# A change to a kernel

A Trainium2 kernel in raw Bass. Each change is traced through the code before it is run; then its result is given, and at the end why.

## The inputs

From the reference program:

~~~python
D_MODEL = 1024
BATCH = 1
SEQ = 512
DEPTH = 1
NSA_HEADS = 8
NSA_GROUPS = 2
HEADS_PER_GROUP = NSA_HEADS // NSA_GROUPS
HEAD_DIM = 64
NSA_WIDTH = NSA_HEADS * HEAD_DIM
KV_WIDTH = NSA_GROUPS * HEAD_DIM
CMP_BLOCK = 32
CMP_STRIDE = 16
CMP_HIDDEN = 256
SEL_BLOCK = 64
SEL_TOPK = 16
WINDOW = 512
Q_BLOCK = 64
ROPE_THETA = 10000.0
FORCED_SCORE = 1.0e4
NEG = -1.0e30
S5_WIDTH = D_MODEL // 2
S5_GROUP = 16
S5_GROUPS = S5_WIDTH // S5_GROUP
S5_STATE = 64
DT_MIN = 1.0e-3
DT_MAX = 1.0e-1
N_BRANCHES = 2
RMS_EPS = 1.0e-6
D_IN = NSA_WIDTH + 6 * KV_WIDTH + 3 * NSA_HEADS + NSA_WIDTH + 2 * S5_WIDTH + N_BRANCHES * D_MODEL
kernel_name = "hybrid_nsa_s5_gated_block"
~~~

The reference program's inputs, by name, type and shape:

~~~text
x: float32 [1, 512, 1024]
norm_g: float32 [1, 1024]
w_in: float32 [1, 1024, 4888]
cmp_pos_k: float32 [1, 32, 64]
cmp_pos_v: float32 [1, 32, 64]
cmp_w1_k: float32 [1, 2048, 256]
cmp_w2_k: float32 [1, 256, 64]
cmp_w1_v: float32 [1, 2048, 256]
cmp_w2_v: float32 [1, 256, 64]
s5_lam_re: float32 [1, 32, 64]
s5_lam_im: float32 [1, 32, 64]
s5_log_dt: float32 [1, 32]
s5_b_re: float32 [1, 32, 64, 16]
s5_b_im: float32 [1, 32, 64, 16]
s5_c_re: float32 [1, 32, 16, 64]
s5_c_im: float32 [1, 32, 16, 64]
s5_d: float32 [1, 512]
w_glu: float32 [1, 512, 512]
b_glu: float32 [1, 512]
w_proj_nsa: float32 [1, 512, 1024]
w_proj_s5: float32 [1, 512, 1024]
w_out: float32 [1, 1024, 1024]
final_g: float32 [1024]
~~~

## The kernel

This version passes the check below. Parts that the changes do not touch are left out, as marked.

~~~python
from contextlib import ExitStack
import concourse.bass as bass
from concourse import mybir
F32 = mybir.dt.float32
F32R = mybir.dt.float32r
ALU = mybir.AluOpType
ACT = mybir.ActivationFunctionType
AX_X = mybir.AxisListType.X
P = 128
T, D = 512, 1024
NT = T // P
KT = D // P
HEADS, GROUPS, DH = 8, 2, 64
HPG = HEADS // GROUPS
NC = 32
S5W = 512
SG, SC, SN = 32, 16, 64
CH = 4
NCH = T // CH
RUN, NRUN = 8, NCH // 8
RUN2 = 4
GP = SG // 2
EPS = 1.0e-6
BIG = 1.0e30
TWO_PI = 6.283185307179586
MAGIC = 12582912.0
PI_A, PI_B = 6.28125, 0.0019340515136718750
PI_C = TWO_PI - PI_A - PI_B
COL = dict(q=0, kc=512, vc=640, ksl=768, vsl=896, kwi=1024, vwi=1152, gl=1280, gn=1304, u=1816, gs=2328,
           mga=2840, mgb=3864)
VAL_N = 2 * P + 3 * HEADS
B_SHIFTS = 4
B_LENGTH = P * SC - (B_SHIFTS - 1)
NRAW, NSPLIT = 3, 2
BLK = 1024
def weight_blocks():
    b = [(f"u{t}", 1) for t in range(4)] + [(f"q{t}", 1) for t in range(4)]
    b += [(n, 1) for n in ("ksl", "kwi", "kc", "vc", "val0", "val1", "val2", "gs0", "gs1")]
    b += [(n, 1) for n in ("gs2", "gs3", "gn0", "gn1", "gn2", "glu0", "gn3", "glu1")]
    for dp in range(4):
        parts = [(f"pb{dp}", 1), (f"mgb{2 * dp}", 1), (f"mgb{2 * dp + 1}", 1)]
        b += parts[1:] + parts[:1] if dp == 0 else parts
        b += [(f"pa{dp}", 1), (f"mga{2 * dp}", 1), (f"mga{2 * dp + 1}", 1)]
    b += [(f"wa{n}", 1) for n in range(4)]
    b += [(f"wo{q}_{h}", 1) for q in (2, 3) for h in range(2)]
    return b
O_LOW_AHEAD = ["gn3", "glu1"]
F_LOW_AFTER = ["gn3", "glu1", "mgb0", "mgb1"]
O_LOW_AFTER = ["mgb0", "pb0"]
def tiles_at(step, steps):
    n = NT // len(steps)
    k = steps.index(step)
    return range(n * k, n * k + n)
TILE_SETS = ((3,), (0, 1), (2,))
def attention_steps():
    return [(r, b, tiles) for r in range(HPG) for b in range(2) for tiles in TILE_SETS]
def width(tiles):
    return sum(P * (i + 1) for i in tiles)
def tile_offsets(tiles):
    return [(i, width(tiles[:k])) for k, i in enumerate(tiles)]
VAL_KT = [(0, 3), (3, 6), (6, 8)]
FILL = dict(gn1=(0, 4), gn2=(6, 9), glu0=(12, 13), glu1=(15, 16), gn3=(18, 20), glu2=(22, 23), glu3=(24, 25),
            MB0=(26, 27))
FILL_BANK = dict(glu3=0, MB0=1)
def fill_pieces():
    at = {}
    for job, (s0, s1) in FILL.items():
        n = 4 if job[:3] == "glu" else KT
        cuts = [n * k // (s1 - s0 + 1) for k in range(s1 - s0 + 2)]
        for k in range(s1 - s0 + 1):
            at[s0 + k] = (job, cuts[k], cuts[k + 1])
    return at
D_TERM_AT, GELU_AT, Z_SPLIT_AT = (5, 6), (7,), (8, 9)
BOTH_COPIES = (4, 5, 6)
LAG = 3
LOW_BEHIND = dict(gn3=11, glu1=16, mgb0=20)
O_LOW_BEHIND = (10, 15, 21)
F_LOW_BEHIND = (13, 17, 23)
def bank_plan():
    uses, reads, jobs = [0] * 8, [0] * 8, {}
    def use(job, bank, nreads=1, nfills=1):
        before = reads[bank]
        uses[bank] += nfills
        reads[bank] += nreads
        jobs[job] = (bank, before, uses[bank], reads[bank])
    ring = [0]
    def pj(job, nreads=1, banks=tuple(range(8))):
        use(job, banks[ring[0] % len(banks)], nreads)
        ring[0] += 1
    use("G", 0)
    for kt in range(KT):
        use(f"xT{kt}", kt)
    use("u0", 0)
    use("PAR", 1)
    use("B", 2, 4)
    for t, b in ((1, 1), (2, 0)):
        use(f"u{t}", b)
    for r in range(2):
        use(f"CT{r}", 3 + r, 3)
    use("u3", 1)
    use("q0", 3, 2)
    use("q1", 4, 2)
    use("WT0", 0)
    use("WT1", 1)
    use("q2", 2, 2)
    use("WT2", 0)
    use("WT3", 1)
    use("KR", 6)
    use("q3", 3, 2)
    for m, b in enumerate((4, 0, 1, 2)):
        use(f"S{m}", b, 1 + m % 2)
    use("ksl", 6)
    for m, b in enumerate((4, 0, 1, 2)):
        use(f"S{4 + m}", b, 1 + m % 2)
    use("kwi", 3)
    use("kc", 4, 8)
    use("vc", 2, 8)
    for i, b in enumerate((0, 1, 3, 4)):
        use(f"V{i}", b, 2)
    use("H", 2, 2)
# ... lines 121 to 126 left out
    use("VCMP", 1, 4)
    for m, b in enumerate((2, 3)):
        use(f"SCC{m}", b, 2)
    use("gn0", 4)
    for m in range(8):
        use(f"Y{m}", (0, 5, 6, 7)[m % 4])
    for g, b in enumerate((4, 5)):
        use(f"PET{g}", b)
    steps = attention_steps()
    NS = len(steps)
    for s in range(NS + LAG + 1):
        w = s - LAG
        if s < NS:
            for g in range(GROUPS):
                use(f"S{g}_{s}", 2 * (s % 2) + g, len(steps[s][2]))
        if 0 <= w < NS:
            for g in range(GROUPS):
# ... lines 144 to 146 left out
        for job in FILL:
# ... lines 148 to 162 left out
def build_program(nc, a, out):
# ... lines 164 to 172 left out
    NS = len(steps)
    pieces = fill_pieces()
    rows_before = [2 * sum(len(t) for _, _, t in steps[:s]) for s in range(NS + 1)]
    J = bank_plan()
    ctx = ExitStack()
    with ctx:
        def sb(name, shape, dt=F32):
            return ctx.enter_context(nc.sbuf_tensor(name, shape, dt))
        def shared(name, size, *sets):
            made = {}
            for tensors in sets:
                with ExitStack() as once:
                    for n, shape, dt in tensors:
                        made[n] = once.enter_context(nc.sbuf_tensor(n, shape, dt))
            sb(name, [P, size])
            return made
        hT_hi = sb("hT_hi", [P, KT, T], F32R)
        hT_lo = sb("hT_lo", [P, KT, T], F32R)
# ... lines 191 to 247 left out
        def sg_nsa(t):
            return (tmp[:, 2, :], tmp[:, 3, :], sg_third[:, :])[t % 3]
# ... lines 250 to 272 left out
        g_in = sb("g_in", [P, KT])
# ... lines 274 to 278 left out
        bank = [ctx.enter_context(nc.psum_tensor(f"bank{i}", [P, 512], F32)) for i in range(8)]
# ... lines 280 to 284 left out
        def power_table(tile, n):
            first, count = table_at[n]
            return tile[:, first:first + 2 * count * GP].rearrange("p (r k q) -> p r k q", r=2, k=count)
# ... lines 288 to 290 left out
        def sem(name):
            return ctx.enter_context(nc.semaphore(name))
# ... lines 293 to 298 left out
        hi_done, lo_done, part_used = (sem(n) for n in ("w_hi_done", "w_lo_done", "w_part_used"))
        first_low = sem("first_low_half")
        ssq_done, half_var_done, sqrt_done, xs_done, hhi_done = (sem(n) for n in (
            "ssq_done", "half_variance_done", "sqrt_done", "x_scaled", "hT_hi_done"))
# ... lines 303 to 327 left out
        u_scr = nc.dram_tensor("u_scratch", (S5W, CH, NCH), F32, kind="Internal").ap()
        y_scr = nc.dram_tensor("y_scratch", (S5W, CH, NCH), F32, kind="Internal").ap()
        w4 = W[:, :, :, :].rearrange("p (q r) e c -> p r q e c", r=2)
        def bk(job):
            return bank[J[job][0]]
        def open_bank(eng, job):
            b, before, _, _ = J[job]
            if before:
                eng.wait_ge(drained[b], before)
        def fill(ins, job):
            ins.then_inc(filled[J[job][0]], 1)
        def wait_fill(eng, job):
            b, _, fills, _ = J[job]
            eng.wait_ge(filled[b], fills)
        def drain(ins, job):
            ins.then_inc(drained[J[job][0]], 1)
        def wait_copied(eng, job):
            b, before, _, _ = J[job]
            eng.wait_ge(drained[b], before + 1)
        def wait_drained(eng, job):
            b, _, _, reads = J[job]
            eng.wait_ge(drained[b], reads)
# ... lines 350 to 368 left out
        def wait_used(eng, name):
            if last_job(name) is None:
                eng.wait_ge(part_used, part_at[name])
            else:
                wait_fill(eng, last_job(name))
# ... lines 374 to 377 left out
        def slot(name):
            return split_at[name] % NSPLIT
# ... lines 380 to 401 left out
        def view(buf, s, dims):
            return buf[:, s, 0:dims[0] * dims[1]].rearrange("p (k n) -> p k n", n=dims[1])
        def wdims(name):
            return block_source(name)[1]
        def split_views(name):
            dims = wdims(name)
            if name == "wo3_1":
                return [f[:, 0:2, :].rearrange("p a t -> p (a t)").rearrange("p (k n) -> p k n", n=dims[1]) for f in (f_hi, f_lo)]
            return [view(w, slot(name), dims) for w in (w_hi, w_lo)]
# ... lines 411 to 413 left out
        def _(sp):
            for i in range(NT):
                sp.dma_start(x_sb[:, i, :], a["x"][0, P * i:P * i + P, :]).then_inc(x_in[i], 16)
            def u_to_scratch():
                for t in range(4):
                    wait_drained(sp, f"u{t}")
                    sp.dma_start(u_scr[P * t:P * t + P], u_perm[:, t]).then_inc(u_out, 16)
            def u_from_scratch():
                sp.wait_ge(u_out, 64)
                by_pos = u_scr.rearrange("(q r c) s k -> r s c q k", r=2, c=SC)
                for par in range(2):
                    for e in range(CH):
                        row = SN * par + SC * e
                        sp.dma_start(U_sh[row:row + SC], by_pos[par, CH - 1 - e]).then_inc(u_in, 16)
            def y_through_scratch():
                for m in range(8):
                    wait_drained(sp, f"Y{m}")
                by_pos = y_scr.rearrange("(q r c) s k -> r s c q k", r=2, c=SC)
                for par in range(2):
                    for j in range(CH):
                        for h in range(2):
                            row = SN * (par if h == 0 else 1 - par) + SC * j
                            gps = slice(GP // 2 * h, GP // 2 * h + GP // 2)
                            sp.dma_start(by_pos[par, j][:, gps], Y_sb[row:row + SC, gps]).then_inc(y_out, 16)
                sp.wait_ge(y_out, 16 * 4 * CH)
                sp.dma_start(yT[:, :, :], y_scr.rearrange("(t p) s k -> p t (s k)", p=P)).then_inc(y_in, 16)
            def compression_weights(i):
                if i == 0:
                    wait_fill(sp, f"xT{KT - 1}")
                elif i == 1:
                    wait_fill(sp, "KR")
                else:
                    sp.wait_ge(compressed, i - 1)
                for r, n in enumerate("kv"):
                    w = a["cmp_w1_" + n][0].rearrange("(kt p) n -> p kt n", p=P)[:, 4 * i:4 * i + 4, :]
                    sp.dma_start((w1_even, w1_odd)[i % 2][:, r], w).then_inc(w1_in[i % 2], 16)
            def shifted_lags():
                wait_drained(sp, "KR")
                sp.wait_ge(lags_zero, 1)
                for j in range(CH):
                    down = SC * (CH - 1 - j)
                    for first, last in ((0, SN), (SN, P)) if down else ((0, P),):
                        sp.dma_start(lags[first + down:last, j], KR[first:last - down]).then_inc(lags_in, 16)
            def load(dst, src, s):
                sp.dma_start(dst, src).then_inc(s, 16)
# ... lines 459 to 471 left out
            def c_loads():
                for r, n in enumerate(("s5_c_re", "s5_c_im")):
                    load(c_nat[:, r], a[n][0].rearrange("g c p -> (g c) p").rearrange("(t q) p -> q t p", q=P), c_in)
            def const_loads():
                load(causal[:, :], a["causal"], consts_in)
                load(cmask[:, :, :, :], a["cmask"], consts_in)
                for r, n in enumerate("kv"):
                    load(w2[:, r], a["cmp_w2_" + n][0].rearrange("(h p) d -> p h d", p=P), cmp_in)
            for k, (name, split) in enumerate(blocks):
# ... lines 481 to 488 left out
                if k >= NRAW:
                    if k == NRAW:
                        sp.wait_ge(first_low, 1)
                    before, was_split = blocks[k - NRAW]
                    if was_split:
                        sp.wait_ge(lo_done, split_at[before] + 1)
                    else:
                        wait_used(sp, before)
# ... lines 497 to 536 left out
        def _(pl):
            def rates_and_zeros():
                pl.wait_ge(dt_row_in, 16)
                nc.gpsimd.tensor_copy(par_rows[0:GP, 2, :].rearrange("p (r n) -> p r n", r=2),
                                      dt_in[0:GP, :].unsqueeze(2).broadcast_to((GP, 2, SN))).then_inc(dt_spread, 1)
                nc.gpsimd.memset(flat_k[:, :, :, NC - 1:NC], 0.0).then_inc(flat_zero, 1)
                nc.gpsimd.memset(kcT[:, :, :], 0.0).then_inc(kc_zero, 1)
                nc.gpsimd.memset(flat_v[:, :, :, NC - 1:NC], 0.0).then_inc(flat_zero, 1)
            def behind_normalise(s):
                pl.wait_ge(p_done, rows_before[s + 1])
            def low_part(lo, whole, hi, tiles, ready, signal):
                pl.wait_ge(ready, tiles[-1] + 1)
                for t in tiles:
                    nc.gpsimd.tensor_tensor(lo[:, t, :], whole[:, t, :], hi[:, t, :].bitcast(F32),
                                            ALU.subtract).then_inc(signal, 1)
            def key_low(b):
                pl.wait_ge(khi_done, b + 1)
                nc.gpsimd.tensor_tensor(kr_lo[:, b, :], kr[:, b, :], k_hi[b][:, :].bitcast(F32),
                                        ALU.subtract).then_inc(k_split, 1)
            def query_low(n, s=None):
                pl.wait_ge(qhi_done, n + 1)
                if s is not None:
                    behind_normalise(s)
                nc.gpsimd.tensor_tensor(qr_lo[:, n, :], qr[:, n, :], q_hi[n].bitcast(F32),
                                        ALU.subtract).then_inc(q_split, 1)
# ... lines 562 to 579 left out
            for j, name in enumerate(split_names):
                if j == 0:
                    pl.wait_ge(first_low, 1)
                pl.wait_ge(hi_done, j + 1)
                if name == "glu0":
# ... lines 585 to 597 left out
                if j == 0:
                    hi, lo, whole = (v[:, KT // 2:KT] for v in (hi, lo, whole))
                nc.gpsimd.tensor_tensor(lo, whole, hi.bitcast(F32), ALU.subtract).then_inc(lo_done, 1)
                if j == 0:
                    rates_and_zeros()
# ... lines 603 to 633 left out
        def _(ac):
            ac.dma_start(ident[:, :], a["ident"]).then_inc(ident_in, 16)
            ac.dma_start(hid[0:KT, 0].rearrange("p h n -> p (h n)"), a["norm_g"][0].rearrange("(k p) -> k p", p=P)).then_inc(g_row_in, 16)
            def split_hi(j):
                name = split_names[j]
                dims, k = wdims(name), block_at[name]
                ac.wait_ge(raw_full[k % NRAW], raw_count[name])
                if name == "wo3_1":
                    wait_fill(ac, "B7")
                elif j >= NSPLIT:
                    wait_used(ac, split_names[j - NSPLIT])
                nc.scalar.activation(split_views(name)[0], view(raw, k % NRAW, dims), ACT.Copy)\
                    .then_inc(hi_done, 1)
            def after(name):
                if split_at[name] + NSPLIT < len(split_names):
                    split_hi(split_at[name] + NSPLIT)
            def evacuate(job, dst, src, func=ACT.Copy, **kw):
                wait_fill(ac, job)
                drain(nc.scalar.activation(dst, src, func, **kw), job)
            ac.wait_ge(ident_in, 16)
            nc.scalar.activation(rms[:, 5, 0:2], ident[:, 0:2], ACT.Sqrt)
            def square(i):
                ac.wait_ge(x_in[i], 16)
                junk = (qr, qn)[i // 2][:, 2 * (i % 2):2 * (i % 2) + 2, :].rearrange("p a b -> p (a b)")
                nc.scalar.activation(junk, x_sb[:, i, :], ACT.Square, accum_out=rms[:, 0, i:i + 1]).then_inc(ssq_done, 1)
            def root(i0, i1):
                ac.wait_ge(ssq_done, i1)
                nc.scalar.activation(rms[:, 2, i0:i1], rms[:, 0, i0:i1], ACT.Sqrt, scale=1.0 / D, bias=eps_col[:, 0:1])\
                    .then_inc(sqrt_done, 1)
            square(0)
            square(1)
            ac.wait_ge(eps_set, 1)
            root(0, 2)
            evacuate("G", g_in[:, :], bk("G")[:, 0:KT])
            square(2)
            root(2, 3)
            square(3)
            root(3, 4)
            split_hi(0)
            wait_drained(ac, "G")
            for kt in range(KT):
                wait_fill(ac, f"xT{kt}")
                nc.scalar.activation(hT_hi[:, kt, :], bk(f"xT{kt}")[:, :], ACT.Copy, scale=g_in[:, kt:kt + 1])\
                    .then_inc(hhi_done, 1)
            split_hi(1)
            wait_drained(ac, "PAR")
            nc.scalar.activation(s5p[:, 0, :], pcol[:, 2 * GP:3 * GP], ACT.Exp).then_inc(s5_dt, 1)
            def evacuate_u(t):
                evacuate(f"u{t}", u_perm[:, t].rearrange("p s (j m) -> p s j m", m=NRUN),
                         bk(f"u{t}")[:, :].rearrange("p (m j s) -> p s j m", s=CH, j=RUN))
                after(f"u{t}")
            evacuate_u(0)
            ac.wait_ge(s5_arg, 1)
            nc.scalar.activation(s5p[:, 3, :], s5p[:, 1, :], ACT.Exp).then_inc(s5_act, 1)
            nc.scalar.activation(s5p[:, 4, :], s5p[:, 2, :], ACT.Sin).then_inc(s5_act, 1)
            nc.scalar.activation(s5p[:, 5, :], s5p[:, 2, :], ACT.Sin, scale=0.5).then_inc(s5_act, 1)
            for t in range(1, 4):
                evacuate_u(t)
            ac.wait_ge(bb_built, 2)
            for ri in range(2):
                for par in range(2):
                    nc.scalar.activation(w4[SN * ri:SN * ri + SN, par, :, 0, :], bb[SN * par:SN * par + SN, ri], ACT.Copy)\
                        .then_inc(w_first, 1)
            def swap_halves(job, dst, at, scale):
                to = 32 * (at ^ 1)
                nc.scalar.activation(dst[to:to + 32], bk(job)[32 * at:32 * at + 32, :], ACT.Copy, scale=scale)\
                    .then_inc(halves_swapped, 1)
            def copy_out(job, swap, scale):
                wait_fill(ac, job)
                for at in range(2):
                    swap_halves(job, swap, at, scale)
                after(job)
                for at in range(2, 4):
                    swap_halves(job, swap, at, scale)
            def query(r):
                copy_out(f"q{r}", q_swap[:, r, :], -0.125)
                evacuate(f"q{r}", qn[:, r, :], bk(f"q{r}")[:, :], scale=-0.125)
            def lag_weights(m):
                evacuate(f"WT{m}", WT[:, 4 * m:4 * m + 4, :].rearrange("p a b -> p (a b)"), bk(f"WT{m}")[:, :])
            def states(m):
                ri, quarter = m % 2, m // 2
                into = X[:, ri, 4 * quarter:4 * quarter + 4, 1:RUN + 1, :].rearrange("p q j m -> p q (j m)")
                src = bk(f"S{m}")[:, :].rearrange("p (q k) -> p q k", k=NCH)
                if ri == 0:
                    evacuate(f"S{m}", into, src)
                else:
                    for par in range(2):
                        evacuate(f"S{m}", into[SN * par:SN * par + SN], src[SN * (1 - par):SN * (1 - par) + SN])
            query(0)
            ac.wait_ge(rope_in, 16)
            ac.wait_ge(w_built, 8)
            nc.scalar.activation(sin_ps[:, :], rope[:, 2, :], ACT.Copy).then_inc(sin_set, 1)
            query(1)
            for m in (0, 1):
# ... lines 728 to 741 left out
            for k in range(2):
                lag = slice(2 * k, 2 * k + 2)
                nc.scalar.activation(TT[:, :, lag, :].rearrange("p g j c -> p j g c"), lags[:, lag], ACT.Copy).then_inc(tt_built, 1)
            after("vc")
            after("val0")
# ... lines 747 to 753 left out
            def gate_s5(t):
                evacuate(f"gs{t}", sg_s5[:, t, :], bk(f"gs{t}")[:, :], ACT.Silu)
                after(f"gs{t}")
# ... lines 757 to 766 left out
            def query_hi(r):
                nc.scalar.activation(q_hi[r], qr[:, r, :], ACT.Copy).then_inc(qhi_done, 1)
            wait_fill(ac, "VCMP")
            for b in range(2):
                nc.scalar.activation(k_hi[b][:, :], kr[:, b, :], ACT.Copy).then_inc(khi_done, 1)
            ac.wait_ge(qr_done, HPG)
            ac.wait_ge(pool_carry, 8)
            query_hi(0)
            gate_s5(3)
            def cmp_exp(m):
                ac.wait_ge(cs_done, m + 1)
                e = e_cmp[:, 2 * m:2 * m + 2]
                nc.scalar.activation(e, e, ACT.Exp, scale=-1.0).then_inc(ce_done, 1)
            def copy_y(m):
                gp = GP // 2 * (m % 2) + m // 2 * 2
                evacuate(f"Y{m}", Y_sb[:, gp:gp + 2, :].rearrange("p a b -> p (a b)"), bk(f"Y{m}")[:, 0:2 * NCH])
            tanh_user = [None]
            def tanh_free(user):
                if tanh_user[0]:
                    wait_drained(ac, tanh_user[0])
                tanh_user[0] = user
            def fill_part(job):
                kind, t = job[:-1], int(job[-1])
                wait_fill(ac, job)
                tanh_free(job)
                bias = half_bias[:, t:t + 1] if kind == "glu" else 0.0
                nc.scalar.activation(tmp[:, 0, :], bk(job)[:, :], ACT.Tanh, scale=0.5, bias=bias).then_inc(th_done, 1)
                if kind != "glu":
                    after(job)
                elif t % 2:
                    after(f"glu{t // 2}")
            def copy_probs(w):
                n = width(steps[w][2])
                if w >= 2:
                    ac.wait_ge(pv_done, 2 * (w - 1))
                evacuate(f"PT1_{w}", probT[:, 2 * (w % 2) + 1, 0:n], bk(f"PT1_{w}")[:, 0:n])
# ... lines 803 to 839 left out
            for dp in range(4):
                for kind, user in (("MB", "B"), ("MA", "A")):
                    for d in (2 * dp, 2 * dp + 1):
# ... lines 843 to 848 left out
                        tanh_free(f"{user}{d}")
                        drain(nc.scalar.activation(tmp[:, 0, :], bk(f"{kind}{d}")[:, :], ACT.Tanh, scale=0.5), f"{kind}{d}")
                        if not gate_first:
                            after(f"mg{user.lower()}{d}")
                        elif d % 2:
                            after("pb0")
            nc.scalar.activation(rms[:, 5, 2:4], ident[:, 0:2], ACT.Sqrt)
            def square(n, i, cols):
                junk = (qr, z)[n % 2][:, i, 0:cols.stop - cols.start]
                nc.scalar.activation(junk, r_sb[:, i, cols], ACT.Square, accum_out=ssq4[:, i, n:n + 1]).then_inc(fin_sq, 1)
            for n in range(4):
                after(f"wa{n}")
            for i in range(NT):
                ac.wait_ge(r_done, i + 1)
                square(0, i, slice(0, 512))
            after("wo2_0")
            after("wo2_1")
            for i in range(NT):
                ac.wait_ge(r_done, NT + 1 + i // 2)
                square(1, i, slice(512, 768))
            for i in range(NT):
                ac.wait_ge(r_done, NT + 3 + i)
                square(2, i, slice(768, 1024))
                ac.wait_ge(fin_sq, 2 * NT + i + 1)
                ac.wait_ge(part_done, 1)
                nc.scalar.activation(rms[:, 2, i:i + 1], ssq4[:, i, 2:3], ACT.Sqrt, scale=1.0 / D, bias=fin_part[:, 0, i:i + 1])\
                    .then_inc(fin_sqrt, 1)
                ac.wait_ge(root_done, i + 1)
                ac.wait_ge(rg_done, 2)
                nc.scalar.activation(r_sb[:, i, 0:512], r_sb[:, i, 0:512], ACT.Copy, scale=rms[:, 3, i:i + 1])\
                    .then_inc(y_ready[i], 1)
            ac.wait_ge(y_ready[NT - 1], 1)
            ac.dma_start(out[0, T - P:T, 0:512], r_sb[:, NT - 1, 0:512]).then_inc(stored, 16)
        @block.tensor
        def _(pe):
            def mm3(dst, w, x, first, last):
                nc.tensor.matmul(dst, w[0], x[1], start=first, stop=False, skip_group_check=True)
                nc.tensor.matmul(dst, w[1], x[0], start=False, stop=False, skip_group_check=True)
                return nc.tensor.matmul(dst, w[0], x[0], start=False, stop=last, skip_group_check=True)
            def weights(name):
                pe.wait_ge(lo_done, split_at[name] + 1)
                return split_views(name)
            def hT(kt, cols=slice(0, T)):
                return hT_hi[:, kt, cols], hT_lo[:, kt, cols]
            def channel_major(job, name, kts=(0, KT)):
                w = weights(name)
                if kts[0] == 0:
                    open_bank(pe, job)
                for kt in range(*kts):
                    ins = mm3(bk(job)[:, :], [v[:, kt, :] for v in w], hT(kt), kt == 0, kt == KT - 1)
                    if kt == KT - 1:
                        fill(ins, job)
            def half_block(job, name, x, cols, kts=(0, 4)):
                w = weights(name)
                if kts[0] == 0:
                    open_bank(pe, job)
                for kt in range(*kts):
                    ins = mm3(bk(job)[:, :], [v[:, kt, cols:cols + P] for v in w], [v[:, kt, :] for v in x], kt == 0, kt == 3)
                if kts[1] == 4:
                    fill(ins, job)
            def four_transposes(job, sources):
                open_bank(pe, job)
                for n, src in enumerate(sources):
                    ins = nc.tensor.transpose(bk(job)[:, P * n:P * n + P], src, ident[:, :])
                fill(ins, job)
            pe.wait_ge(ident_in, 16)
            pe.wait_ge(g_row_in, 16)
            fill(nc.tensor.transpose(bk("G")[:, 0:KT], hid[0:KT, 0].rearrange("p h n -> p (h n)"), ident[0:KT, 0:KT]), "G")
            for n in range(20):
                nc.tensor.transpose(bank[7][:, 0:P], ident[:, :], ident[:, :])
            open_bank(pe, "xT0")
            for i in range(NT):
                pe.wait_ge(xs_done, i + 1)
                for kt in range(KT):
                    ins = nc.tensor.transpose(bk(f"xT{kt}")[:, P * i:P * i + P], x_sb[:, i, P * kt:P * kt + P], ident[:, :])
                    if i == NT - 1:
                        fill(ins, f"xT{kt}")
            def first_products():
                w_h, w_l = split_views("u0")
                x_h, x_l = hT_hi, hT_lo
                dst = bk("u0")[:, :]
                wait_drained(pe, "xT0")
                pe.wait_ge(first_low, 1)
                for kt in range(KT + 1):
                    if kt < KT:
                        pe.wait_ge(hhi_done, kt + 1)
                        if kt == KT // 2:
                            pe.wait_ge(lo_done, 1)
                        nc.tensor.matmul(dst, w_h[:, kt, :], x_h[:, kt, :], start=(kt == 0), stop=False, skip_group_check=True)
                        nc.tensor.matmul(dst, w_l[:, kt, :], x_h[:, kt, :], start=False, stop=False, skip_group_check=True)
                    if kt > 0:
                        wait_drained(pe, f"xT{kt - 1}")
                        ins = nc.tensor.matmul(dst, w_h[:, kt - 1, :], x_l[:, kt - 1, :], start=False, stop=(kt == KT),
                                               skip_group_check=True)
                fill(ins, "u0")
            first_products()
            pe.wait_ge(rows_in, 16 * 6)
            pe.wait_ge(dt_spread, 1)
            open_bank(pe, "PAR")
            for n in range(7):
                rows_n, c = (GP, GP * n) if n < 5 else (4, 5 * GP + 4 * (n - 5))
                ins = nc.tensor.transpose(bk("PAR")[:, c:c + rows_n], par_rows[0:rows_n, n, :], ident[0:rows_n, 0:rows_n])
            fill(ins, "PAR")
            pe.wait_ge(b_in, 16 * 2 * B_SHIFTS)
            open_bank(pe, "B")
            n = B_SHIFTS * GP
            for r in range(2):
                for c in range(0, SC, B_SHIFTS):
                    at = GP * (SC * r + c)
                    chans = b_rows[0:n, r, :].rearrange("q (p c) -> q p c", c=SC)[:, :, c]
                    ins = nc.tensor.transpose(bk("B")[:, at:at + n], chans, ident[0:n, 0:n])
            fill(ins, "B")
            channel_major("u1", "u1")
            channel_major("u2", "u2")
            pe.wait_ge(c_in, 16 * 2)
            for r in range(2):
                open_bank(pe, f"CT{r}")
                for t in range(4):
                    ins = nc.tensor.transpose(bk(f"CT{r}")[0:SN, P * t:P * t + P], c_nat[:, r, t, :], ident[:, :])
                fill(ins, f"CT{r}")
            for n in ("u3", "q0", "q1"):
                channel_major(n, n)
            def lag_weights(m):
                four_transposes(f"WT{m}", [W[:, 2 * gp:2 * gp + 2].rearrange("p g e c -> p (g e c)")
                                           for gp in range(4 * m, 4 * m + 4)])
            pe.wait_ge(w_built, 8)
            pe.wait_ge(w_first, 4)
            for m in (0, 1):
                lag_weights(m)
            channel_major("q2", "q2")
            for m in (2, 3):
                lag_weights(m)
# ... lines 981 to 983 left out
            for g in range(SG):
                gp, par = g // 2, g % 2
                ins = nc.tensor.matmul(bk("KR")[SN * par:SN * par + SN, SC * gp:SC * gp + SC],
                                       W[:, g].rearrange("p e c -> p (e c)"), CS[:, g, :], start=True, stop=True,
                                       skip_group_check=True)
            fill(ins, "KR")
            channel_major("q3", "q3")
            def states(quarter):
                for ri in range(2):
                    open_bank(pe, f"S{2 * quarter + ri}")
                for k in range(4):
                    gp = 4 * quarter + k
                    for ri in range(2):
                        for par in range(2):
                            rows = slice(SN * par, SN * par + SN)
                            to = SN * (par if ri == 0 else 1 - par)
                            ins = nc.tensor.matmul(bk(f"S{2 * quarter + ri}")[to:to + SN, NCH * k:NCH * k + NCH],
# ... lines 1001 to 1120 left out
            def turned_compressed():
                pe.wait_ge(cm_done, 1)
                for g in range(GROUPS):
                    four_transposes(f"PET{g}", [e_cmp[:, i, HPG * g:HPG * g + HPG, :].rearrange("p h c -> p (h c)")
                                                for i in range(NT)])
                wait_drained(pe, "VCMP")
# ... lines 1127 to 1143 left out
            def blocks_of(tiles):
                return [(kt, [(i, c) for i, c in tile_offsets(tiles) if i >= kt]) for kt in range(tiles[-1] + 1)]
            def transposes(w):
                tiles = steps[w][2]
                for g in range(GROUPS):
                    job = f"PT{g}_{w}"
                    pe.wait_ge(p_done, rows_before[w] + len(tiles) * (g + 1))
                    open_bank(pe, job)
                    col = 0
# ... lines 1153 to 1220 left out
            def merged(kt, i):
                return [v[:, kt, P * i:P * i + P] for v in (m_hi, m_lo)]
# ... lines 1223 to 1236 left out
            for h in range(2):
                w = weights(f"wo2_{h}")
                for m in range(2):
# ... lines 1240 to 1247 left out
                    if h == 1:
                        fill(ins, job)
                if h == 0:
                    ins.then_inc(part_used, 1)
            w = weights("wo3_0"), weights("wo3_1")
            pe.wait_ge(r_done, NT)
            for i in range(NT):
                open_bank(pe, f"W3_{i}")
                for kt in range(KT):
                    ins = mm3(bk(f"W3_{i}")[:, 0:256], merged(kt, i), [v[:, kt % 4, :] for v in w[kt // 4]], kt == 0, kt == KT - 1)
                fill(ins, f"W3_{i}")
        @block.vector
        def _(ve):
            V = nc.vector
            chain = [0]
            def link(ins):
                chain[0] += 1
                ins.then_inc(dve, 1)
                ve.wait_ge(dve, chain[0])
            def tt(o, x, y, op):
                link(V.tensor_tensor(o, x, y, op))
            def ts(o, x, s1, s2, op0, op1=None):
                link(V.tensor_scalar(o, x, s1, s2, op0, op1) if op1 is not None else V.tensor_scalar(o, x, s1, None, op0))
            def stt(o, x, s, y, op0, op1):
                link(V.scalar_tensor_tensor(out=o, in0=x, scalar=s, in1=y, op0=op0, op1=op1))
            MUL, ADD, SUB = ALU.mult, ALU.add, ALU.subtract
            V.memset(eps_col[:, :], EPS).then_inc(eps_set, 1)
            def inverse_root(signal_sqrt, count, i0, i1, signal, signal_count):
                half, root, inv, t = (rms[:, n, i0:i1] for n in (1, 2, 3, 4))
                ve.wait_ge(signal_sqrt, count)
                link(V.reciprocal(inv, root))
                if i1 - i0 == 1:
                    stt(t, inv, half, inv, MUL, MUL)
                else:
                    tt(t, inv, inv, MUL)
                    tt(t, t, half, MUL)
                V.scalar_tensor_tensor(out=inv, in0=t, scalar=1.5, in1=inv, op0=ADD, op1=MUL).then_inc(signal, 1)
                ve.wait_ge(signal, signal_count)
            for k, (i0, i1) in enumerate(((0, 2), (2, 3), (3, 4))):
                ve.wait_ge(ssq_done, i1)
                V.tensor_scalar(rms[:, 1, i0:i1], rms[:, 0, i0:i1], -0.5 / D, -0.5 * EPS, MUL, ADD).then_inc(half_var_done, 1)
                ve.wait_ge(half_var_done, k + 1)
                inverse_root(sqrt_done, k + 1, i0, i1, inv_done, k + 1)
                for i in range(i0, i1):
                    V.tensor_scalar(x_sb[:, i, :], x_sb[:, i, :], rms[:, 3, i:i + 1], None, MUL).then_inc(xs_done, 1)
            ve.wait_ge(hi_done, 1)
            whole = view(raw, 0, wdims("u0"))
            V.tensor_tensor(split_views("u0")[1][:, 0:KT // 2], whole[:, 0:KT // 2], split_views("u0")[0][:, 0:KT // 2].bitcast(F32), SUB)\
                .then_inc(first_low, 1)
            wait_drained(ve, "G")
            for kt in range(KT):
                ve.wait_ge(hhi_done, kt + 1)
                drain(V.scalar_tensor_tensor(out=hT_lo[:, kt, :], in0=bk(f"xT{kt}")[:, :], scalar=g_in[:, kt:kt + 1],
                                             in1=hT_hi[:, kt, :].bitcast(F32), op0=MUL, op1=SUB), f"xT{kt}")
            wait_fill(ve, "PAR")
            drain(V.tensor_copy(pcol[:, :], bk("PAR")[:, 0:88]), "PAR")
            wait_drained(ve, "PAR")
            row = lambda n: s5p[:, n - 3, :] if n > 2 else pcol[:, GP * n:GP * n + GP]
            LRE, LIM, DT, MRE, ARG, MAG, SIN, SINH, N, ARE, AIM, DEN, AM1, ZRE, ZIM, T1, T2 = (
                row(n) for n in (0, 1, 3, 4, 5, 6, 7, 8, 9, 10, 11, 12, 13, 14, 15, 16, 17))
            ve.wait_ge(s5_dt, 1)
            tt(MRE, LRE, DT, MUL)
            tt(ARG, LIM, DT, MUL)
            ts(N, ARG, 1.0 / TWO_PI, MAGIC, MUL, ADD)
            ts(N, N, MAGIC, None, SUB)
            stt(ARG, N, -PI_A, ARG, MUL, ADD)
            stt(ARG, N, -PI_B, ARG, MUL, ADD)
            stt(ARG, N, -PI_C, ARG, MUL, ADD)
            V.tensor_scalar(ARG, ARG, 3.1415925, -3.1415925, ALU.min, ALU.max).then_inc(s5_arg, 1)
            ve.wait_ge(s5_act, 3)
            tt(T1, SINH, SINH, MUL)
            ts(T1, T1, -2.0, 1.0, MUL, ADD)
            tt(ARE, MAG, T1, MUL)
            tt(AIM, MAG, SIN, MUL)
            tt(T1, LRE, LRE, MUL)
# ... lines 1323 to 1331 left out
            tt(T2, AM1, LIM, MUL)
            tt(T1, T1, T2, SUB)
            tt(ZIM, T1, DEN, MUL)
            def per_channel(v):
                return v.unsqueeze(2).broadcast_to((P, GP, SC))
            ta, tb = (t[:, 0:GP * SC].rearrange("p (q c) -> p q c", q=GP) for t in (pb_sb, sx_a))
            wait_fill(ve, "B")
            b_re, b_im = (bk("B")[:, GP * SC * r:GP * SC * (r + 1)].rearrange("p (c q) -> p q c", q=GP) for r in range(2))
            for o, (z0, z1), op in ((bb[:, 0], (ZRE, ZIM), SUB), (bb[:, 1], (ZIM, ZRE), ADD)):
                drain(V.tensor_tensor(ta, b_re, per_channel(z0), MUL), "B")
                ins = V.tensor_tensor(tb, b_im, per_channel(z1), MUL)
                drain(ins, "B")
                ve.wait_ge(drained[J["B"][0]], J["B"][1] + (2 if op is SUB else 4))
                V.tensor_tensor(o, ta, tb, op).then_inc(bb_built, 1)
                ve.wait_ge(bb_built, 1 if op is SUB else 2)
            def powers(dst, base_re, base_im, count):
                link(V.tensor_copy(dst[:, 0, 0], base_re))
                link(V.tensor_copy(dst[:, 1, 0], base_im))
                n = 1
                while n < count:
                    by_re, by_im = pwt[:, 0, :, 0:n], pwt[:, 1, :, 0:n]
                    fr, fi = (dst[:, r, n - 1].unsqueeze(1).unsqueeze(1).broadcast_to((P, 2, n, GP)) for r in range(2))
                    tt(by_re, dst[:, :, 0:n], fr, MUL)
                    tt(by_im, dst[:, :, 0:n], fi, MUL)
                    tt(dst[:, 0, n:2 * n], by_re[:, 0], by_im[:, 1], SUB)
                    tt(dst[:, 1, n:2 * n], by_im[:, 0], by_re[:, 1], ADD)
                    n *= 2
            powers(pw_sb, ARE, AIM, CH)
            link(V.tensor_copy(pw[:, :, :, :], pw_sb[:, :, :, :]))
            def products(table, n, re, im, cross, qs):
                shape = (P, GP // 2, n, SC)
                size = GP // 2 * n * SC
                pr, pi = (table[:, r, 0:n, qs].rearrange("p k q -> p q k").unsqueeze(3).broadcast_to(shape) for r in range(2))
                xr, xi = (v[:, qs].unsqueeze(2).broadcast_to(shape) for v in (re, im))
                pa, pb = (t[:, 0:size].rearrange("p (q k c) -> p q k c", q=GP // 2, k=n) for t in (sx_a, pb_sb))
                link(V.tensor_tensor(pa, pr, xi if cross else xr, MUL))
                link(V.tensor_tensor(pb, pi, xr if cross else xi, MUL))
                return pa, pb
# ... lines 1370 to 1378 left out
            for ri in range(2):
                for h, qs in enumerate(halves):
                    pa, pb = products(pw, CH - 1, bb[:, 0], bb[:, 1], ri == 1, qs)
                    for par in range(2):
                        rows = slice(SN * par, SN * par + SN)
                        V.tensor_tensor(w4[SN * ri:SN * ri + SN, par, qs, 1:CH, :], pa[rows], pb[rows],
                                        ADD if ri else SUB).then_inc(w_built, 1)
                    ve.wait_ge(w_built, 4 * ri + 2 * h + 2)
            def build_e(cross, h):
                pa, pb = products(pw_sb, CH, CT[:, 0], CT[:, 1], cross, halves[h])
                V.tensor_tensor(E[int(cross)][:, halves[h]], pa, pb, SUB if cross else ADD).then_inc(e_built, 1)
                ve.wait_ge(e_built, 2 * int(cross) + h + 1)
            ve.wait_ge(rope_in, 16)
            def rotate(n, job, dst, swap, sine, cos, done, count):
                wait_fill(ve, job)
                ve.wait_ge(halves_swapped, 4 * (n + 1))
                tt(sx_a[:, :], swap, sine, MUL)
                if n < HPG:
                    wait_copied(ve, job)
                drain(V.tensor_tensor(dst, bk(job)[:, :], cos, MUL), job)
                wait_drained(ve, job)
                V.tensor_tensor(dst, dst, sx_a[:, :], ADD).then_inc(done, 1)
                ve.wait_ge(done, count)
            def rotate_q(r):
                rotate(r, f"q{r}", qr[:, r, :], q_swap[:, r, :], sin_ps[:, :], rope[:, 0, :], qr_done, r + 1)
            def rotate_k(b, sine):
                rotate(HPG + b, ("ksl", "kwi")[b], kr[:, b, :], k_swap[:, b, :], sine, rope[:, 1, :], kr_done, b + 1)
            def flatten(r):
                job, flat = (("kc", flat_k), ("vc", flat_v))[r]
                wait_fill(ve, job)
                for jp in range(2):
                    to = slice(DH * jp, DH * jp + DH)
                    for g in range(GROUPS):
                        src = bk(job)[DH * g:DH * g + DH, :].rearrange("p (n k j) -> p j k n", k=8, j=2)
                        for kh in range(2):
                            ins = V.tensor_tensor(flat[to, 8 * kh:8 * kh + 8, g, 0:NC - 1], src[:, jp, :, kh:kh + NC - 1],
                                                  pos[to, r, 8 * kh:8 * kh + 8].unsqueeze(2).broadcast_to((DH, 8, NC - 1)),
                                                  ADD)
                            drain(ins, job)
# ... lines 1418 to 1434 left out
            def per_group(v, width):
                return v.unsqueeze(1).unsqueeze(3).broadcast_to((P, 2, GP, width))
            def step(dst, src, power, width):
                n = 2 * GP * width
                ta, tb = (t[:, 0:n].rearrange("p (r b c) -> p r b c", r=2, b=GP) for t in (sx_a, sx_b))
                tt(ta, src, per_group(power[0], width), MUL)
                tt(tb, src, per_group(power[1], width), MUL)
                tt(dst, dst, ta, ADD)
                tt(dst[:, 0], dst[:, 0], tb[:, 1], SUB)
                tt(dst[:, 1], dst[:, 1], tb[:, 0], ADD)
# ... lines 1445 to 1457 left out
            def run_step(j):
                step(X[:, :, :, j, :], X[:, :, :, j - 1, :], (pw[:, 0, CH - 1], pw[:, 1, CH - 1]), NRUN)
# ... lines 1460 to 1489 left out
            for m in range(2):
# ... lines 1491 to 1500 left out
                link(V.tensor_reduce(low, e, AX_X, ALU.min))
                V.tensor_tensor(e, e, low.unsqueeze(3).broadcast_to((P, 2, HEADS, NC)), SUB).then_inc(cs_done, 1)
            for i in range(NT):
                wait_drained(ve, f"V{i}")
# ... lines 1505 to 1538 left out
            def gate_pair(c):
                job = f"O{c}"
                ve.wait_ge(pv_done, 12 * (c + 1))
                wait_drained(ve, f"gn{c}")
                if c > 0:
                    ve.wait_ge(oT_split, c)
                drain(V.tensor_tensor(tmp[:, 1, :], bk(job)[:, :], sg_nsa(c), MUL), job)
            def pair_high(c):
                wait_drained(ve, f"O{c}")
                V.tensor_copy(oT_hi[:, c, :], tmp[:, 1, :]).then_inc(ohi_done, 1)
# ... lines 1549 to 1553 left out
            def masked(s, g):
                job = f"S{g}_{s}"
                wait_fill(ve, job)
                for k, (i, c) in enumerate(tile_offsets(steps[s][2])):
                    n = P * (i + 1)
                    drain(V.tensor_tensor_reduce(prob[:, s % 4, g, c:c + n], bk(job)[:, c:c + n], causal[:, T - n:T], 1.0,
                                                 3.0e38, ADD, ALU.min, nmax[:, s % 4, g, k:k + 1]), job)
            def copy_probs(w):
                n = width(steps[w][2])
                wait_fill(ve, f"PT0_{w}")
                if w >= 2:
                    ve.wait_ge(pv_done, 2 * (w - 1))
                drain(V.tensor_copy(probT[:, 2 * (w % 2), 0:n], bk(f"PT0_{w}")[:, 0:n]), f"PT0_{w}")
                if w in BOTH_COPIES:
                    wait_fill(ve, f"PT1_{w}")
                    drain(V.tensor_copy(probT[:, 2 * (w % 2) + 1, 0:n], bk(f"PT1_{w}")[:, 0:n]), f"PT1_{w}")
            def normalise(s):
                r, b, tiles = steps[s]
                ve.wait_ge(e_done, rows_before[s + 1])
                n = len(tiles)
                link(V.reciprocal(coef[:, s % 4, :, 0:n], den[:, s % 4, :, 0:n]))
                for g in range(GROUPS):
                    for k, (i, c) in enumerate(tile_offsets(tiles)):
                        pi = prob[:, s % 4, g, c:c + P * (i + 1)]
                        V.tensor_scalar(pi, pi, coef[:, s % 4, g, k:k + 1], gate[:, i, HPG * g + r, 1 + b:2 + b], MUL, MUL)\
                         .then_inc(p_done, 1)
# ... lines 1580 to 1611 left out
            for dp in range(4):
# ... lines 1613 to 1617 left out
                for d in (2 * dp, 2 * dp + 1):
# ... lines 1619 to 1625 left out
                    link(V.tensor_copy(m_hi[:, d, :], tmp[:, 3, :]))
                    V.tensor_tensor(m_lo[:, d, :], tmp[:, 3, :], m_hi[:, d, :].bitcast(F32), SUB).then_inc(m_split, 1)
                    ve.wait_ge(m_split, d + 1)
            ve.wait_ge(x_again, 16)
            ve.wait_ge(gfin_in, 16)
            def residual(job, tiles, cols):
                wait_fill(ve, job)
                n, width = tiles.stop - tiles.start, cols.stop - cols.start
                r2 = r_sb[:, tiles, cols]
                V.scalar_tensor_tensor(out=r2, in0=bk(job)[:, 0:n * width].rearrange("p (i c) -> p i c", i=n), scalar=0.125,
                                       in1=r2, op0=MUL, op1=ADD).then_inc(r_done, 1)
            def times_gain(tiles, cols):
                r = r_sb[:, tiles, cols]
                n, width = tiles.stop - tiles.start, cols.stop - cols.start
                V.tensor_tensor(r, r, gfin[:, cols].unsqueeze(1).broadcast_to((P, n, width)), MUL).then_inc(rg_done, 1)
            for i in range(NT):
                residual(f"WA{i}", slice(i, i + 1), slice(0, 512))
# ... lines 1643 to 1664 left out
def shape_constants():
# ... lines 1666 to 1671 left out
    cos2, sin2 = np.tile(cos, (4, 1)), np.tile(np.concatenate([-sin, sin]), (2, 1))
# ... lines 1673 to 1681 left out
_INS = ["x", "norm_g", "w_in", "cmp_pos_k", "cmp_pos_v", "cmp_w1_k", "cmp_w2_k", "cmp_w1_v", "cmp_w2_v", "s5_lam_re",
        "s5_lam_im", "s5_log_dt", "s5_b_re", "s5_b_im", "s5_c_re", "s5_c_im", "s5_d", "w_glu", "b_glu", "w_proj_nsa",
        "w_proj_s5", "w_out", "final_g"]
def kernel(**inputs):
# ... lines 1686 to 1691 left out
    for name, v in given.items():
        v = np.ascontiguousarray(v)
        arrays[f"in_{name}"] = v
        args[name] = nc.dram_tensor(f"in_{name}", v.shape, mybir.dt.from_np(v.dtype), kind="ExternalInput").ap()
    out = nc.dram_tensor("out_0", (1, T, D), F32, kind="ExternalOutput").ap()
# ... lines 1697 to 1700 left out
~~~

## The check

Each version is built for the chip and then run in the instruction-level simulator with its race detector on. The run must end, and the outputs must be finite and agree with the reference within bounds. A version can fail by a data race, a semaphore race, a deadlock, NaN or inf, wrong values, a read of memory that it has not written, or a refusal by the build. The simulator fills memory that was never written with NaN and refuses most reads of bytes that still belong to an earlier tile.

## Change 1, to the kernel above

~~~diff
--- before.py
+++ after.py
@@ -70,6 +70,8 @@
         for k in range(s1 - s0 + 1):
             at[s0 + k] = (job, cuts[k], cuts[k + 1])
     return at
+def halves_first(kt):
+    return (slice(0, T // 2), slice(T // 2, T)) if kt == 0 else (slice(0, T),)
 D_TERM_AT, GELU_AT, Z_SPLIT_AT = (5, 6), (7,), (8, 9)
 BOTH_COPIES = (4, 5, 6)
 LAG = 3
@@ -89,7 +91,7 @@
         ring[0] += 1
     use("G", 0)
     for kt in range(KT):
-        use(f"xT{kt}", kt)
+        use(f"xT{kt}", kt, len(halves_first(kt)))
     use("u0", 0)
     use("PAR", 1)
     use("B", 2, 4)
@@ -673,8 +675,9 @@
             wait_drained(ac, "G")
             for kt in range(KT):
                 wait_fill(ac, f"xT{kt}")
-                nc.scalar.activation(hT_hi[:, kt, :], bk(f"xT{kt}")[:, :], ACT.Copy, scale=g_in[:, kt:kt + 1])\
-                    .then_inc(hhi_done, 1)
+                for cols in halves_first(kt):
+                    nc.scalar.activation(hT_hi[:, kt, cols], bk(f"xT{kt}")[:, cols], ACT.Copy, scale=g_in[:, kt:kt + 1])\
+                        .then_inc(hhi_done, 1)
             split_hi(1)
             wait_drained(ac, "PAR")
             nc.scalar.activation(s5p[:, 0, :], pcol[:, 2 * GP:3 * GP], ACT.Exp).then_inc(s5_dt, 1)
@@ -890,11 +893,13 @@
                 return split_views(name)
             def hT(kt, cols=slice(0, T)):
                 return hT_hi[:, kt, cols], hT_lo[:, kt, cols]
-            def channel_major(job, name, kts=(0, KT)):
+            def channel_major(job, name, wait_hT=False, kts=(0, KT)):
                 w = weights(name)
                 if kts[0] == 0:
                     open_bank(pe, job)
                 for kt in range(*kts):
+                    if wait_hT:
+                        wait_drained(pe, f"xT{kt}")
                     ins = mm3(bk(job)[:, :], [v[:, kt, :] for v in w], hT(kt), kt == 0, kt == KT - 1)
                     if kt == KT - 1:
                         fill(ins, job)
@@ -923,25 +928,8 @@
                     ins = nc.tensor.transpose(bk(f"xT{kt}")[:, P * i:P * i + P], x_sb[:, i, P * kt:P * kt + P], ident[:, :])
                     if i == NT - 1:
                         fill(ins, f"xT{kt}")
-            def first_products():
-                w_h, w_l = split_views("u0")
-                x_h, x_l = hT_hi, hT_lo
-                dst = bk("u0")[:, :]
-                wait_drained(pe, "xT0")
-                pe.wait_ge(first_low, 1)
-                for kt in range(KT + 1):
-                    if kt < KT:
-                        pe.wait_ge(hhi_done, kt + 1)
-                        if kt == KT // 2:
-                            pe.wait_ge(lo_done, 1)
-                        nc.tensor.matmul(dst, w_h[:, kt, :], x_h[:, kt, :], start=(kt == 0), stop=False, skip_group_check=True)
-                        nc.tensor.matmul(dst, w_l[:, kt, :], x_h[:, kt, :], start=False, stop=False, skip_group_check=True)
-                    if kt > 0:
-                        wait_drained(pe, f"xT{kt - 1}")
-                        ins = nc.tensor.matmul(dst, w_h[:, kt - 1, :], x_l[:, kt - 1, :], start=False, stop=(kt == KT),
-                                               skip_group_check=True)
-                fill(ins, "u0")
-            first_products()
+            pe.wait_ge(first_low, 1)
+            channel_major("u0", "u0", wait_hT=True)
             pe.wait_ge(rows_in, 16 * 6)
             pe.wait_ge(dt_spread, 1)
             open_bank(pe, "PAR")
@@ -1296,9 +1284,10 @@
                 .then_inc(first_low, 1)
             wait_drained(ve, "G")
             for kt in range(KT):
-                ve.wait_ge(hhi_done, kt + 1)
-                drain(V.scalar_tensor_tensor(out=hT_lo[:, kt, :], in0=bk(f"xT{kt}")[:, :], scalar=g_in[:, kt:kt + 1],
-                                             in1=hT_hi[:, kt, :].bitcast(F32), op0=MUL, op1=SUB), f"xT{kt}")
+                for n, cols in enumerate(halves_first(kt)):
+                    ve.wait_ge(hhi_done, 1 + n if kt == 0 else kt + 2)
+                    drain(V.scalar_tensor_tensor(out=hT_lo[:, kt, cols], in0=bk(f"xT{kt}")[:, cols], scalar=g_in[:, kt:kt + 1],
+                                                 in1=hT_hi[:, kt, cols].bitcast(F32), op0=MUL, op1=SUB), f"xT{kt}")
             wait_fill(ve, "PAR")
             drain(V.tensor_copy(pcol[:, :], bk("PAR")[:, 0:88]), "PAR")
             wait_drained(ve, "PAR")
~~~

### Trace

1. The diff, hunk by hunk.
- New `halves_first(kt)`: two slices, 0:256 and 256:512, when kt is 0; otherwise one slice 0:512.
- `bank_plan`: `use(f"xT{kt}", kt, len(halves_first(kt)))`. The xT0 read count on bank 0 goes from 1 to 2.
- ACT loop: `hT_hi[:, kt, cols]` is written from `bk(f"xT{kt}")[:, cols]`, one `hhi_done` increment per slice, 9 in all.
- `channel_major` gains `wait_hT=False` ahead of `kts`, with `wait_drained(pe, f"xT{kt}")` inside the loop.
- `first_products` is removed. `pe.wait_ge(first_low, 1)` and `channel_major("u0", "u0", wait_hT=True)` stand in its place.
- DVE loop: `hT_lo` is written per slice, with waits on `hhi_done` and one drain per slice.

2. Bank 0 counts. G uses bank 0 first with one read, so its `wait_drained` value is 1. For xT0, before is 1, fills reach 2 and reads reach 3. For u0, before is 3. DVE issues two drains for xT0, taking `drained[0]` from 1 to 2 to 3. `wait_drained(pe, "xT0")` therefore waits for 3, after both halves of `hT_lo`. The plan agrees with the drains. Banks 1 to 7 still get one xT read each; PAR on bank 1 opens at 1.

3. The values of `hhi_done`. ACT gives 1 for xT0 columns 0:256, 2 for columns 256:512, 3 for xT1, 6 for xT4 and 9 for xT7. The DVE expression `1 + n if kt == 0 else kt + 2` gives 1, 2, 3, 6 and 9 at the same places. No `hT_hi` slice is read by DVE before its own write. The earlier PE waits on this semaphore left with `first_products`; no other wait on it is printed.

4. Waits removed with `first_products`: `xT0` drained, `first_low` 1, `hhi_done` kt+1, `lo_done` 1 at kt 4, and the drain of each `xT{kt-1}`. Does PE still have `hT_hi` ready? `mm3` at kt comes after `wait_drained(pe, f"xT{kt}")`. That drain is the completion of a DVE instruction issued only after its `hhi_done` wait passed, so ACT's write precedes it. For kt 0 the value 3 cannot be met until both slices are drained. This ordering holds by way of DVE.

5. Weights for u0. `weights("u0")` waits `lo_done` for `split_at["u0"] + 1`; u0 is the first block, so the value is 1. Pool's job 0 covers the views `[:, KT // 2:KT]`, and DVE's `first_low` covers `0:KT // 2`. Both are waited for before the products. `w_hi` is covered because Pool waits for `hi_done` before its subtraction. No cycle appears: ACT needs only the xT fills, DVE needs ACT, and PE needs DVE.

6. PSUM accumulation for u0. `mm3` starts with `first=True` only at kt 0, and seven more trips follow without start, so the last `stop` and the fill come at kt 7. One group is open in bank 0, and its opening wait of 3 is past all reads of xT0. This is sound.

7. The changed signature. A caller passing `kts` as the third positional argument would now set `wait_hT` instead. The printed calls `channel_major("u1", "u1")`, `("u2", "u2")`, `(n, n)`, `("q2", "q2")` and `("q3", "q3")` pass two arguments. The filler calls lie in omitted lines, so nothing is claimed about them.

8. Legality. Each half is a 256-element unit-step run. Columns 256:512 start 1024 bytes into the bank, aligned for fp32. ACT and DVE may both read PSUM, and each DVE instruction has a single PSUM tensor input; the other is `hT_hi` in SBUF. `g_in` is a [P, 1] scalar already in use. No new tensor is allocated, so the shape rules close this.

9. Which engines touch bank 0 between the fill of xT0 and its last drain?
- ACT instruction a: reads columns 0:256 of bank 0, `hhi_done` 1.
- ACT instruction b: reads columns 256:512 of bank 0, `hhi_done` 2.
- DVE instruction a: after `hhi_done` 1, reads columns 0:256 of bank 0.
- DVE instruction b: after `hhi_done` 2, reads columns 256:512.
Between ACT b and DVE a there is no wait in either direction. ACT issues b without asking about DVE, and DVE a needs only the first increment. Both cover all 128 partitions. The bytes are disjoint, but the bank and all four quadrants are the same.

10. Does disjointness of columns save it? The Trainium skill's PSUM page says that two engines on one bank and quadrant at once raise `PSUM_COLLISION`, reads against reads included, disjoint columns included, and that readers mostly get wrong data. So it does not. Before the change DVE waited `hhi_done` kt+1, when ACT had finished the whole of bank kt and moved to bank kt+1; the same spacing still holds for kt 1 to 7. Only kt 0 lost it.

11. Does some earlier DVE work keep the two apart? DVE precedes the loop with the `first_low` subtraction of 4 x 128 = 512 fp32 elements, after `hi_done` 1, and `wait_drained(ve, "G")`. That may shift DVE a, but it is timing, not a dependency. If DVE is ready first, it starts as ACT a completes, just as ACT b runs. Elsewhere the kernel separates such readers: `rotate` calls `wait_copied(ve, job)` before DVE reads a query bank that ACT also copies. That line is unnecessary for bytes or for drain totals, and it fits a rule against two readers in one bank. No matching line stands between ACT b and DVE a.

12. Weighing. Drain counts, `hhi_done` values, weight readiness and the accumulation group all close. The one fault found is the unordered pair of step 9, ACT on `bk("xT0")[:, 256:512]` and DVE on `bk("xT0")[:, 0:256]`, met early in the run. The printed waits leave them concurrent, so the forecast is a PSUM bank conflict reported as a data race. Remaining doubt lies in whether the detector counts read against read, and in the unseen filler calls.

Verdict before the run: it fails with a data race (chance of passing: 22 in 100).

### Result

The version failed with a data race.

~~~text
PsumBankConflict: PSUM bank conflict (core 0): DVE READ(bank0) and the earlier Activation READ(bank0) both use PSUM bank 0, partitions 0-31, and nothing orders them: the earlier instruction is Activation instruction #14 and engine DVE is only synchronized with Activation instructions through #13.
Prior Instruction I-502 : ACT Activation out=[dt.float32r@hT_hi_set+256:[[4096, 128], [1, 256]]] in=[dt.float32@bank0_set+256:[[512, 128], [1, 256]], 0, dt.float32@g_in_set:[[8, 128], [1, 1]], 0] func=ActivationFunctionType.Copy  update:S[hT_hi_done]++1
Current Instruction I-4080 : DVE TensorScalarPtr wait:S[hT_hi_done]>=1 out=[dt.float32r@hT_lo_set:[[4096, 128], [1, 256]]] in=[dt.float32@bank0_set:[[512, 128], [1, 256]], dt.float32@g_in_set:[[8, 128], [1, 1]], dt.float32@hT_hi_set:[[4096, 128], [1, 256]]] op0=AluOpType.mult reverse0=False op1=AluOpType.subtract reverse1=False apply_transpose=False is_tensor_scalar_addr=False is_scalar_tensor_tensor=True is_tensor_tensor_scan=False negate_second_output=False  update:S[bank0_drained]++1
~~~

## Trying a fix

Step 9 found this fault: Activation I-502, instruction #14, reads `bank0` columns 256:512 and raises `hhi_done` to 2, while DVE I-4080 reads columns 0:256 after only `hhi_done` >= 1, synchronized through #13. DVE's first half must wait for 2.

~~~diff
--- before.py
+++ after.py
@@ -1286,5 +1286,5 @@
             for kt in range(KT):
                 for n, cols in enumerate(halves_first(kt)):
-                    ve.wait_ge(hhi_done, 1 + n if kt == 0 else kt + 2)
+                    ve.wait_ge(hhi_done, kt + 2)
                     drain(V.scalar_tensor_tensor(out=hT_lo[:, kt, cols], in0=bk(f"xT{kt}")[:, cols], scalar=g_in[:, kt:kt + 1],
                                                  in1=hT_hi[:, kt, cols].bitcast(F32), op0=MUL, op1=SUB), f"xT{kt}")
~~~

At kt 0 both DVE halves now wait for `hhi_done` 2, so Activation has left bank 0; kt 1 to 7 keep 3 to 9. The halves and the drain total of 3 stay, and ACT waits for nothing new from DVE, so no cycle appears. The remaining risk is a fault the first one hid, chiefly a left-out filler call that passes `kts` as third positional argument; a keyword there is likely. Chance of passing: 90 in 100.

The patched version passed the check.

The run confirms that DVE may start on bank 0 once both ACT reads are done, and that no second fault shows in the simulator; the patched version was not run on a chip. The patch cures the fault. Both slices and the new u0 path stay, but the overlap of DVE's first half with ACT's second is given up. The wait at n = 1 now repeats the one at n = 0. The forecast's keyword in the filler calls is a guess at left-out lines.

## Why change 1 failed

The deciding rule is that two engines may not use one PSUM bank and quadrant at once, reads included; the PSUM page of the Trainium skill states it for disjoint columns too. Before the change ACT read each bank whole in one instruction, and DVE's wait for `kt + 1` came after it.

By that page a chip would be harmed whenever the two reads overlap: a `PSUM_COLLISION` error, and readers that mostly get wrong data. The code does not prevent the overlap. No chip run was made.

The trace in hindsight. The forecast was right. Steps 9 and 10 decided it and hold: the first lists the four readers of bank 0 and the missing wait, the second supplies the rule, reads against reads and disjoint columns included.

The recount agrees: `hhi_done` 1, 2, 3, 6, 9; bank 0 drains 1, 2, 3; u0 opening at 3. Step 11's hesitation over timing carries no weight, since earlier DVE work makes no dependency.

The result settles step 12's doubt about read against read. The patched version keeps the new `channel_major` signature, `pe.wait_ge(first_low, 1)` and the removal of `first_products`, so its pass settles step 7's doubt about unseen calls for the simulator.

To carry over. When a change splits one engine's read of a PSUM bank into pieces and lets a second engine start after the first piece, check that a chain of waits, in one direction or the other, orders each remaining access of the first engine against the second engine's accesses to that bank and quadrant, even where the columns are disjoint and both only read.
